# Gated-linear-attention stage: new placement of the per-tile state outer products and the modulation products in the tensor engine's loop

A Trainium2 kernel in raw Bass, reviewed for correctness before it was run.

## The reference

~~~python
import jax, jax.numpy as jnp
from jax import lax
import numpy as np
D_MODEL = 1024
BATCH = 1
SEQ = 1024
DEPTH = 1
DEC_BATCH = 8
DEC_SEQ = 8
PAST_LEN = 1024
PAGE_SIZE = 128
SB_HEADS = 8
SB_HEAD_DIM = 64
SB_WIDTH = SB_HEADS * SB_HEAD_DIM
SB_BLOCK = 128
SB_BIAS_INIT = -6.0
GLA_HEADS = 4
GLA_KEY_DIM = 64
GLA_VAL_DIM = 128
GLA_QK_WIDTH = GLA_HEADS * GLA_KEY_DIM
GLA_V_WIDTH = GLA_HEADS * GLA_VAL_DIM
GLA_GATE_RANK = 16
GLA_GATE_TEMP = 16.0
GLA_CHUNK = 16
MIX_WIDTH = SB_WIDTH + GLA_V_WIDTH
D_FF = 4 * D_MODEL
NORM_EPS = 1e-6
IN_SPLITS = (SB_WIDTH, SB_WIDTH, SB_WIDTH, GLA_QK_WIDTH, GLA_QK_WIDTH, GLA_V_WIDTH, GLA_V_WIDTH, GLA_GATE_RANK)
IN_WIDTH = 3 * SB_WIDTH + 2 * GLA_QK_WIDTH + 2 * GLA_V_WIDTH + GLA_GATE_RANK
kernel_name = "stickbreak_gla_hybrid_step"
def rms_norm(x, gain):
    xf = x.astype(jnp.float32)
    y = xf * lax.rsqrt(jnp.mean(xf * xf, axis=-1, keepdims=True) + NORM_EPS)
    return (y * gain.astype(jnp.float32)).astype(x.dtype)
def split_columns(p):
    parts, start = [], 0
    for w in IN_SPLITS:
        parts.append(p[..., start:start + w])
        start += w
    return parts
def sb_block(q, k, v, q_pos, k_pos, bias):
    z = (jnp.einsum("bqhd,bkhd->bhqk", q, k).astype(jnp.float32) * (SB_HEAD_DIM ** -0.5)
         + bias.astype(jnp.float32)[None, :, None, None])
    causal = (k_pos[None, :] < q_pos[:, None])[None, None]
    log_stay = jnp.where(causal, jax.nn.log_sigmoid(-z), 0.0)
    log_after = lax.cumsum(log_stay, axis=3, reverse=True) - log_stay
    w = jnp.where(causal, jnp.exp(jax.nn.log_sigmoid(z) + log_after), 0.0)
    return jnp.einsum("bhqk,bkhd->bqhd", w.astype(v.dtype), v)
def stick_breaking_attention(q, k, v, q_offset, bias):
    B, Tq, H, Dh = q.shape
    Tk = k.shape[1]
    blk = SB_BLOCK if Tq % SB_BLOCK == 0 else Tq
    n = Tq // blk
    k_pos = jnp.arange(Tk, dtype=jnp.int32)
    q_pos = (q_offset + jnp.arange(Tq, dtype=jnp.int32)).reshape(n, blk)
    qb = q.reshape(B, n, blk, H, Dh).transpose(1, 0, 2, 3, 4)
    ob = lax.map(lambda a: sb_block(a[0], k, v, a[1], k_pos, bias), (qb, q_pos))
    return ob.transpose(1, 0, 2, 3, 4).reshape(B, Tq, H, Dh)
def gla_chunked(q, k, v, log_a, s0):
    B, T, H, DK = q.shape
    DV = v.shape[-1]
    C = GLA_CHUNK if T % GLA_CHUNK == 0 else T
    n = T // C
    def blocks(t):
        return t.astype(jnp.float32).reshape(B, n, C, H, t.shape[-1]).transpose(0, 3, 1, 2, 4)
    qc = blocks(q) * (DK ** -0.5)
    kc, vc, ac = blocks(k), blocks(v), blocks(log_a)
    b = jnp.cumsum(ac, axis=3)
    b_end = b[:, :, :, -1:, :]
    q_dec = qc * jnp.exp(b)
    k_inv = kc * jnp.exp(-b)
    tri = jnp.tril(jnp.ones((C, C), dtype=bool))
    scores = jnp.where(tri, jnp.einsum("bhncd,bhnsd->bhncs", q_dec, k_inv), 0.0)
    o_intra = jnp.einsum("bhncs,bhnsv->bhncv", scores, vc)
    ds = jnp.einsum("bhncd,bhncv->nbhdv", kc * jnp.exp(b_end - b), vc)
    decay = jnp.exp(b_end[:, :, :, 0, :]).transpose(2, 0, 1, 3)
    def step(s, inp):
        dec, d = inp
        return dec[..., None] * s + d, s
    s_final, s_start = lax.scan(step, s0.astype(jnp.float32), (decay, ds))
    o_inter = jnp.einsum("bhncd,nbhdv->bhncv", q_dec, s_start)
    o = (o_intra + o_inter).transpose(0, 2, 3, 1, 4).reshape(B, T, H, DV)
    return o.astype(v.dtype), s_final
def hybrid_layer(x, c, k_past, v_past, gla_s0, q_offset, w_ada, b_ada, g_mix, w_in, b_sb,
                 w_gla_gate, b_gla_gate, g_gla_out, w_out, g_ffn, w_up, w_down):
    B, T, _ = x.shape
    mod = jax.nn.silu(c) @ w_ada + b_ada
    sh1, sc1, ga1, sh2, sc2, ga2 = [m[:, None, :] for m in jnp.split(mod, 6, axis=-1)]
    h = rms_norm(x, g_mix) * (1.0 + sc1) + sh1
    q_sb, k_sb, v_sb, q_g, k_g, v_g, r_g, a_low = split_columns(h @ w_in)
    q_sb = q_sb.reshape(B, T, SB_HEADS, SB_HEAD_DIM)
    k_sb = k_sb.reshape(B, T, SB_HEADS, SB_HEAD_DIM)
    v_sb = v_sb.reshape(B, T, SB_HEADS, SB_HEAD_DIM)
    k_all = k_sb if k_past is None else jnp.concatenate([k_past, k_sb], axis=1)
    v_all = v_sb if v_past is None else jnp.concatenate([v_past, v_sb], axis=1)
    o_sb = stick_breaking_attention(q_sb, k_all, v_all, q_offset, b_sb).reshape(B, T, SB_WIDTH)
    log_a = jax.nn.log_sigmoid((a_low @ w_gla_gate + b_gla_gate).astype(jnp.float32)) / GLA_GATE_TEMP
    o_g, s_new = gla_chunked(q_g.reshape(B, T, GLA_HEADS, GLA_KEY_DIM),
                             k_g.reshape(B, T, GLA_HEADS, GLA_KEY_DIM),
                             v_g.reshape(B, T, GLA_HEADS, GLA_VAL_DIM),
                             log_a.reshape(B, T, GLA_HEADS, GLA_KEY_DIM), gla_s0)
    o_g = rms_norm(o_g, g_gla_out).reshape(B, T, GLA_V_WIDTH) * jax.nn.silu(r_g)
    x = x + ga1 * (jnp.concatenate([o_sb, o_g], axis=-1) @ w_out)
    h2 = rms_norm(x, g_ffn) * (1.0 + sc2) + sh2
    x = x + ga2 * (jnp.square(jax.nn.relu(h2 @ w_up)) @ w_down)
    return x, k_sb, v_sb, s_new
def setup_inputs(seed: int = 0) -> dict:
    key = jax.random.key(seed)
    ks = jax.random.split(key, 24)
    n_pages = PAST_LEN // PAGE_SIZE
    n_used = DEC_BATCH * n_pages
    n_phys = n_used + max(1, n_used // 4)
    f32 = jnp.float32
    nrm = lambda k, s, sc: jax.random.normal(k, s, f32) * sc
    perm = jax.random.permutation(ks[7], n_phys)[:n_used].astype(jnp.int32)
    return {
        "x_prompt": nrm(ks[0], (BATCH, SEQ, D_MODEL), 1.0),
        "x_sample": nrm(ks[1], (DEC_BATCH, DEC_SEQ, D_MODEL), 1.0),
        "c_prompt": nrm(ks[2], (BATCH, D_MODEL), 1.0),
        "c_sample": nrm(ks[3], (DEC_BATCH, D_MODEL), 1.0),
        "cache_k": nrm(ks[4], (DEPTH, n_phys, PAGE_SIZE, SB_HEADS, SB_HEAD_DIM), 1.0),
        "cache_v": nrm(ks[5], (DEPTH, n_phys, PAGE_SIZE, SB_HEADS, SB_HEAD_DIM), 1.0),
        "state_gla": nrm(ks[6], (DEPTH, DEC_BATCH, GLA_HEADS, GLA_KEY_DIM, GLA_VAL_DIM), 0.3),
        "page_table": perm.reshape(DEC_BATCH, n_pages),
        "w_ada": nrm(ks[8], (DEPTH, D_MODEL, 6 * D_MODEL), 0.5 * D_MODEL ** -0.5),
        "b_ada": nrm(ks[9], (DEPTH, 6 * D_MODEL), 0.01),
        "g_mix": 1.0 + nrm(ks[10], (DEPTH, D_MODEL), 0.02),
        "w_in": nrm(ks[11], (DEPTH, D_MODEL, IN_WIDTH), D_MODEL ** -0.5),
        "b_sb": SB_BIAS_INIT + nrm(ks[20], (DEPTH, SB_HEADS), 0.5),
        "w_gla_gate": nrm(ks[12], (DEPTH, GLA_GATE_RANK, GLA_QK_WIDTH), GLA_GATE_RANK ** -0.5),
        "b_gla_gate": nrm(ks[13], (DEPTH, GLA_QK_WIDTH), 0.01),
        "g_gla_out": 1.0 + nrm(ks[14], (DEPTH, GLA_VAL_DIM), 0.02),
        "w_out": nrm(ks[15], (DEPTH, MIX_WIDTH, D_MODEL), MIX_WIDTH ** -0.5),
        "g_ffn": 1.0 + nrm(ks[16], (DEPTH, D_MODEL), 0.02),
        "w_up": nrm(ks[17], (DEPTH, D_MODEL, D_FF), D_MODEL ** -0.5),
        "w_down": nrm(ks[18], (DEPTH, D_FF, D_MODEL), D_FF ** -0.5),
        "g_final": 1.0 + nrm(ks[19], (D_MODEL,), 0.02),
    }
def reference(x_prompt, x_sample, c_prompt, c_sample, cache_k, cache_v, state_gla, page_table,
              w_ada, b_ada, g_mix, w_in, b_sb, w_gla_gate, b_gla_gate, g_gla_out, w_out,
              g_ffn, w_up, w_down, g_final):
    n_dec = x_sample.shape[0]
    past_len = page_table.shape[1] * cache_k.shape[2]
    xp, xs = x_prompt, x_sample
    kp_l, vp_l, sp_l, ks_l, vs_l, ss_l = [], [], [], [], [], []
    for l in range(DEPTH):
        wl = (w_ada[l], b_ada[l], g_mix[l], w_in[l], b_sb[l], w_gla_gate[l], b_gla_gate[l],
              g_gla_out[l], w_out[l], g_ffn[l], w_up[l], w_down[l])
        s0 = jnp.zeros((xp.shape[0], GLA_HEADS, GLA_KEY_DIM, GLA_VAL_DIM), jnp.float32)
        xp, kp, vp, sp = hybrid_layer(xp, c_prompt, None, None, s0, 0, *wl)
        k_past = cache_k[l][page_table].reshape(n_dec, past_len, SB_HEADS, SB_HEAD_DIM)
        v_past = cache_v[l][page_table].reshape(n_dec, past_len, SB_HEADS, SB_HEAD_DIM)
        xs, kn, vn, sn = hybrid_layer(xs, c_sample, k_past, v_past, state_gla[l], past_len, *wl)
        kp_l.append(kp); vp_l.append(vp); sp_l.append(sp)
        ks_l.append(kn); vs_l.append(vn); ss_l.append(sn)
    y_prompt = rms_norm(xp, g_final)
    y_sample = rms_norm(xs, g_final)
    return (y_prompt, y_sample, jnp.stack(kp_l), jnp.stack(vp_l), jnp.stack(sp_l),
            jnp.stack(ks_l), jnp.stack(vs_l), jnp.stack(ss_l))
_drawn_inputs = setup_inputs
def setup_inputs(seed=0):
    import zlib
    import numpy as np
    out = dict(_drawn_inputs(seed))
    spreads = {}
    factors = {'cache_k': 3.261,
     'b_sb': 7.384,
     'b_gla_gate': 8.0,
     'g_gla_out': 26.539,
     'g_ffn': 6.151,
     'g_final': 7.956}
    for name, (base, spread) in spreads.items():
        noise = np.random.default_rng([zlib.crc32(name.encode()), seed]).standard_normal(out[name].shape)
        drawn = base * np.exp(spread * noise) if base else spread * noise
        out[name] = __import__('jax').numpy.asarray(drawn.astype(out[name].dtype))
    for name, factor in factors.items():
        out[name] = (out[name] * factor).astype(out[name].dtype)
    return out
~~~

## The kernel before

This version passed the check below.

Parts that the change does not touch are left out, as marked.

~~~python
from contextlib import ExitStack, contextmanager
import concourse.bass as bass
from concourse import mybir
F32 = mybir.dt.float32
F32R = mybir.dt.float32r
BF16 = mybir.dt.bfloat16
ALU = mybir.AluOpType
ACT = mybir.ActivationFunctionType
P = 128
D = 1024
KD = D // P
TP = 1024
NSEQ, NEW = 8, 8
TS = NSEQ * NEW
T = TP + TS
NT = TP // P
PAGE = 128
NPAGE = 8
HEADS, HD = 8, 64
SB = HEADS * HD
GH, GK, GV = 4, 64, 128
RANK = 16
IN_W = 3 * SB + 2 * GH * GK + 2 * GH * GV + RANK
FF = 4096
EPS = 1e-6
GATE = 1.0 / 16.0
NEG = -1e30
BIG = 3e38
PANEL = 256
NMOD = 1 + NSEQ
CHUNKS = [(0, 384), (384, 384), (768, 320)]
SUB = 32
QUAD = 32
ROW_Q, ROW_K, ROW_V = 0, SB, 2 * SB
ROW_QG = 3 * SB
ROW_KG = ROW_QG + GH * GK
ROW_VG = ROW_KG + GH * GK
ROW_RG = ROW_VG + GH * GV
ROW_A = ROW_RG + GH * GV
LAST = IN_W - P
VEC_B = 2 * KD + 3
SH1, SC1, GA1, SH2, SC2, GA2 = range(6)
RAW_AT = 224992
GATED_AT = 186848
OUT_RAW1_AT, OUT_HI_AT, OUT_LO_AT, OUT_X_AT = 134912, 143104, 159488, 180224
X_BUFFER = [2, 3, 4, 5, 6, 7, 0, 1, 8]
X_AHEAD = 5
class Program:
    def __init__(self, nc, io, ctx):
        self.nc, self.io, self.ctx = nc, io, ctx
        self.offsets, self.names, self.kept = {}, {}, []
        self.psum = ctx.enter_context(nc.psum_tensor("psum", [P, 8, 512], F32))
# ... lines 53 to 64 left out
        self.projT = nc.dram_tensor("projT", [IN_W, T], F32, kind="Internal").ap()
        self.logdecay = nc.dram_tensor("logdecay", [P, 2, T], F32, kind="Internal").ap()
        self.vgnat = nc.dram_tensor("vgnat", [T, GH * GV], F32, kind="Internal").ap()
    def sb(self, name, shape, dt=F32, ctx=None):
        made = (ctx or self.ctx).enter_context(self.nc.sbuf_tensor(name, shape, dt))
# ... lines 70 to 87 left out
    def sem(self, name):
        return self.nc.alloc_semaphore(name=name)
# ... lines 90 to 142 left out
class FirstNorm:
    UNITS = [(c, k) for c in range(2) for k in range(KD)] + [(3, 0)] + [(2, k) for k in range(KD)]
    SAMPLES = 2 * KD
# ... lines 146 to 258 left out
def stage_start(g, w_in, n1):
    nc, io = g.nc, g.io
    NCH = 2 * D // 512
# ... lines 262 to 405 left out
def stage_project_in(g, w, hT_hi, hT_lo, n1, vst, ahead):
    nc, io = g.nc, g.io
    w_in = io["w_in"][0]
    PANELS = [(ROW_Q, PANEL), (ROW_Q + PANEL, PANEL), (ROW_K, PANEL), (ROW_K + PANEL, PANEL), (LAST, P),
# ... lines 410 to 412 left out
    NB = 6
    groups = [(p, m, c) for c in range(3) for p in range(2) for m in range(2)]
    groups += [(p, m, c) for p in range(2, AP) for m in range(2) for c in range(3)] + [(AP, 0, c) for c in range(3)]
    NF = len(groups)
# ... lines 417 to 421 left out
    GATES = [(m, c) for m in range(2) for c in range(3)]
    GATE_AT = NF + N9
    UNITS_AT = {1: [8, 9], 2: [10, 11, 12], 3: [13, 14, 15], 4: [16, 17, 18], 5: [19, 20, 21], 6: [22, 23, 24]}
    STATS_AT = {1: 8, 2: 6, 3: 7}
    turns = [(f, b) for f in range(4, 8) for b in range(3)]
    NU = len(turns)
# ... lines 428 to 664 left out
class PairOperands:
    LO, HI = slice(0, HD), slice(HD, P)
    def __init__(self, g, ctx):
# ... lines 668 to 676 left out
        self.scaled = g.sem("pa_q_scaled")
        self.s_v = g.sem("pa_v_loaded")
        self.s_b = g.sem("pa_bias_loaded")
        self.s_bz = g.sem("pa_bias_zeroed")
# ... lines 681 to 695 left out
    def load_values(self, sp):
        v = self.g.io["v_prompt"].rearrange("l b (n p) h d -> p (l b n) (h d)", p=P)
        for half in (slice(4, NT), slice(0, 4)):
            sp.dma_start(self.v[:, half, :], v[:, half, :]).then_inc(self.s_v, 16)
    def scale(self, pool, p, slot):
        pool.wait_ge(self.loaded[slot], 32 * (p // 2 + 1))
# ... lines 702 to 733 left out
class FirstSample:
    W_BYTES = 4 * KD * P
# ... lines 736 to 836 left out
def stage_project_gla_and_sample_attention(g, prompt, s_vl, ahead):
    nc, io = g.nc, g.io
    w_in = io["w_in"][0]
    TILES = [ROW_QG + i * P for i in range((ROW_VG - ROW_QG) // P)] + [ROW_RG + i * P for i in range((ROW_A - ROW_RG) // P)]
    assert len(TILES) == NSEQ
    NCOL = HEADS * NEW
    with ExitStack() as ctx:
# ... lines 844 to 881 left out
        s_k = [ahead.s_k, g.sem("sa_k1_loaded")]
        s_v = [g.sem(f"sa_v{i}_loaded") for i in range(2)]
        s_raw = [ahead.s_raw, g.sem("pg_raw1_loaded")]
        s_hi = ahead.s_hi
# ... lines 886 to 911 left out
        O, ZN = g.bank[6], g.bank[7]
        Z = g.psum[:, 4:6, :].rearrange("r b k -> r (b k)")
        TB = g.bank[0:2]
        DB = [g.bank[2], g.bank[3], g.bank[7]]
        with nc.Block() as block:
# ... lines 917 to 947 left out
            def _(pool):
# ... lines 949 to 966 left out
                def v_pages(s):
                    at_least(pool, s_pv, s - 1)
                    load_pages(g, pool, table, io["cache_v"], vpg[s % 2], s, s_v[s % 2])
                def low(i):
                    pool.wait_ge(s_hi, i + 1)
# ... lines 972 to 979 left out
            def _(pe):
# ... lines 981 to 1040 left out
                def values(s, slot, between):
# ... lines 1042 to 1050 left out
                    for p in range(4):
                        q = slice(p * QUAD, (p + 1) * QUAD)
                        pe.matmul(out[q], new[:, bass.ds(s * P + p * QUAD, QUAD)], vnew[:, p * P:(p + 1) * P],
                                  start=True, stop=False, skip_group_check=True)
                    pe.wait_ge(s_v[slot], s // 2 * 128 + 128)
                    for j in range(NPAGE):
                        for p in range(4):
# ... lines 1058 to 1227 left out
def stage_prompt_attention(g, ops, gated):
    QB = 4
    BLOCKS = [(1, j) for j in range(7, -1, -1)] + [(0, j) for j in range(3, -1, -1)]
    NB = len(BLOCKS)
    CARRY = [0, 1, 2, 3, 4, 5, 6, 7, 7, 8, 9, 10]
    NCARRY = 10
    NPAIR = HEADS // 2
    TOTAL = NPAIR * NB
    NZ, NA, NS, NW = 3, 3, 3, 3
    HALF = slice(0, HD), slice(HD, P)
# ... lines 1238 to 1255 left out
    with ExitStack() as ctx:
# ... lines 1257 to 1279 left out
        C, O = g.bank[6], g.bank[7]
        Z = g.psum
# ... lines 1282 to 1286 left out
        with g.nc.Block() as block:
# ... lines 1288 to 1305 left out
            def _(pe):
# ... lines 1307 to 1353 left out
                def multiply(u):
# ... lines 1355 to 1359 left out
                    if u == 0:
                        pe.wait_ge(ops.s_v, 32)
                    for h in range(2):
                        head = (2 * p + h) * HD
# ... lines 1364 to 1456 left out
def stage_gla(g, first_out, gated):
    nc, io = g.nc, g.io
    NSUB = P // SUB
    MID = SUB // 2 - 1
    QS = GK ** -0.5
    HALF = slice(0, GK), slice(GK, P)
    with ExitStack() as ctx:
# ... lines 1464 to 1504 left out
        NADA = 4 * D // 512
        SLOT = [4 + t for t in range(8)] + [t % 4 for t in range(8, 4 * NADA)]
        BEFORE = [max([u for u in range(t) if SLOT[u] == SLOT[t]], default=-1) for t in range(4 * NADA)]
# ... lines 1508 to 1540 left out
        s_f8 = g.sem("gl_last_fin_lo")
        s_v = [g.sem(f"gl_v{i}_loaded") for i in range(3)]
        s_vs = g.sem("gl_v_sample_loaded")
        s_eb = g.sem("gl_exp_bc")
# ... lines 1545 to 1551 left out
        KT, SC, OB, DS, OT, XP = g.bank[0], g.bank[1:3], g.bank[3:5], g.bank[5], g.bank[6], g.bank[0][:, 2 * P:4 * P]
        ADA = [g.bank[b] for b in (7, 6, 7, 7, 7, 7, 7, 7)]
# ... lines 1554 to 1560 left out
        with nc.Block() as block:
            @block.sync
            def _(sp):
                def load_v(i):
                    if i >= 3:
                        sp.wait_ge(s_ds, i - 2)
                        sp.wait_ge(s_oo, i - 1)
                    sp.dma_start(v[i % 3][:], g.vgnat[tile(i)]).then_inc(s_v[i % 3], 16)
                def load_r(n):
                    if n >= 3:
# ... lines 1571 to 1586 left out
                for n in range(N9):
                    if 0 < n < NADA - 2:
                        weights(4 * (n + 2))
                        weights(4 * (n + 2) + 1)
                    if n + 2 < NT:
                        load_v(n + 2)
                    if n < NADA - 2:
                        weights(4 * (n + 2) + 2)
                        weights(4 * (n + 2) + 3)
                    if 3 <= n + 2 < N9:
                        load_r(n + 2)
                sp.wait_ge(s_am, 4 * NADA)
                sp.dma_start(first[:], io["w_out"][0][:, 0:PANEL].rearrange("(k p) c -> p k c", p=P)).then_inc(first_out.s_loaded, 16)
                sp.wait_ge(s_qd, 3 * NT)
# ... lines 1601 to 1644 left out
            def _(act):
# ... lines 1646 to 1715 left out
                for n in range(N9):
# ... lines 1717 to 1721 left out
                    norms(n)
                    if 0 < n < NADA - 1:
                        ada_rows(n + 1)
                    if n + 1 < N9:
# ... lines 1726 to 1737 left out
            def _(dve):
# ... lines 1739 to 1792 left out
                    dve.tensor_tensor(kend[:, :, P:TP], kend[:, :, P:TP], k[:, :, P:TP], ALU.mult).then_inc(s_rk, 1)
                def keys(i):
                    for m in range(2):
                        dve.wait_ge(s_E, 2 * i + m + 1)
                        dve.scalar_tensor_tensor(out=ki[i % 2][:, m], in0=ki[i % 2][:, m], scalar=BIG,
                                                 in1=k[:, m:m + 1, tile(i)].to_broadcast([P, NSUB, P]),
                                                 op0=ALU.min, op1=ALU.mult).then_inc(s_ki, 1)
                    if i >= 2:
                        dve.wait_ge(s_oo, i)
                    if i == 0:
                        dve.wait_ge(s_a, 5)
                    if i == 1:
                        dve.wait_ge(s_re, 2)
                    dve.wait_ge(s_eb, i + 1)
                    dve.scalar_tensor_tensor(out=qdec[i % 2][:], in0=eb[i % 2][:], scalar=QS, in1=q[:, :, tile(i)],
                                             op0=ALU.mult, op1=ALU.mult).then_inc(s_qd, 1)
                    for h in range(2):
                        dve.scalar_tensor_tensor(out=qi[i % 2][HALF[h], :, h, :], in0=nx[HALF[h], :, tile(i)], scalar=QS,
                                                 in1=q[HALF[h], :, tile(i)], op0=ALU.mult, op1=ALU.mult).then_inc(s_qd, 1)
                def scores(i):
                    rows = size(i)
                    s = SC[i % 2][0:rows].rearrange("k (h t) -> k h t", h=GH)[:, :, 0:rows]
                    p = pt[i % 2][0:rows, :, 0:rows]
                    dve.wait_ge(s_sc, i + 1)
                    if i >= 2:
                        dve.wait_ge(s_oo, i - 1)
                    dve.tensor_scalar(p, s, BIG, -BIG, ALU.min, ALU.max).then_inc(s_cl, 1)
                    dve.wait_ge(s_cl, i + 1)
                    if i == 0:
                        dve.wait_ge(s_c, 11)
                    mask = (tri[:] if i else tri8).rearrange("k (o t) -> k o t", o=1).to_broadcast([rows, GH, rows])
                    dve.tensor_tensor(p, p, mask, ALU.mult).then_inc(s_pt, 1)
                def gate_exponent(i):
                    w = size(i)
                    x = sr[i % 2][:, :, 0:w]
                    dve.wait_ge(s_se, 4 * i + 3)
                    dve.scalar_tensor_tensor(out=x, in0=rg[i % 3][:, :, 0:w], scalar=0.0, in1=x, op0=ALU.min,
                                             op1=ALU.subtract).then_inc(s_sd, 1)
                def gate(i):
                    x = sr[i % 2][:, :, 0:size(i)]
                    dve.wait_ge(s_se, 4 * i + 4)
                    dve.tensor_tensor(x, x, rg[i % 3][:, :, 0:size(i)], ALU.mult).then_inc(s_sm, 1)
                def gated_output(i):
                    w = size(i)
                    dve.wait_ge(s_ot, i + 1)
                    if i >= 2:
                        dve.wait_ge(s_fl, i - 1)
                    x = sr[i % 2][:, :, 0:w]
                    dve.wait_ge(s_sm, i + 1)
                    dve.scalar_tensor_tensor(out=fin[i % 2][:, :, 0:w], in0=OT[:].rearrange("v (h t) -> v h t", h=GH)[:, :, 0:w],
                                             scalar=g.vecT[:, 18:19], in1=x, op0=ALU.mult,
                                             op1=ALU.mult).then_inc(s_fin, 1)
                def state(i):
                    dve.wait_ge(s_ds, i + 1)
                    if i == 0:
                        dve.wait_ge(s_a, 6)
                    at_least(dve, s_st, 4 * i)
                    for h in range(GH):
                        r = HALF[h % 2]
                        dve.scalar_tensor_tensor(out=st[r, h, :], in0=st[r, h, :], scalar=dec[r, h // 2, i:i + 1],
                                                 in1=DS[r, h * GV:(h + 1) * GV], op0=ALU.mult, op1=ALU.add).then_inc(s_st, 1)
                def mask_keys(q_):
                    at_least(dve, s_xp, q_ - 1)
                    dve.wait_ge(s_kn, 1)
                    dve.tensor_scalar(kem[q_ % 2][:, :], kns[:], rowm[:, q_:q_ + 1], None, ALU.mult).then_inc(s_km, 1)
                def sample_state(q_):
                    dve.wait_ge(s_xp, q_ + 1)
                    for h in range(GH):
                        r = HALF[h % 2]
                        c0 = h // 2 * GV
                        dve.scalar_tensor_tensor(out=s0[r, q_, h, :], in0=s0[r, q_, h, :], scalar=dec[r, h // 2, NT + q_:NT + q_ + 1],
                                                 in1=XP[r, c0:c0 + GV], op0=ALU.mult, op1=ALU.add).then_inc(s_x, 1)
                scores(0)
                for n in range(N9 + 1):
                    if 0 < n < NADA:
                        ada_mod(n)
                    if n == NADA - 1:
                        scale_gain(dve, g, g.mul2, SC2, KD)
                    if n < NT:
                        keys(n)
                    if n == 0:
                        masked_queries()
                    if n + 1 < NT:
                        key_distances(n + 1)
                    if n == 0:
                        rest_distances()
                    if n > 0:
                        gate(n - 1)
                    if n > 1:
                        sample_state(n - 2)
                    if 0 < n <= NT:
                        state(n - 1)
                    if n < N9:
                        gate_exponent(n)
                    if n == 0:
                        ada_mod(0)
                        rest_kend()
                    if 1 <= n <= NSEQ:
                        mask_keys(n - 1)
                    if n > 0:
                        gated_output(n - 1)
                    if n + 1 < N9:
                        scores(n + 1)
                    if n == NT - 1:
                        dve.wait_ge(s_kt, N9)
                        first_out.split_lo(dve)
                dve.wait_ge(s_fh, N9)
                dve.tensor_tensor(g.op_lo[:, GH:2 * GH, tile(NT - 1)], fin[NT % 2], g.op_hi[:, GH:2 * GH, tile(NT - 1)],
                                  ALU.subtract).then_inc(s_f8, 1)
            @block.tensor
            def _(pe):
                def turn_keys(n):
                    rows = size(n)
                    if n > 0:
                        pe.wait_ge(s_kn, n)
                    if n == 2:
                        pe.wait_ge(s_rk, 1)
                    if n > 2:
                        pe.wait_ge(s_x, 1 + 4 * (n - 2))
                    for m in range(2):
                        last = pe.transpose(KT[0:rows, m * P:(m + 1) * P], kend[:, m, tile(nth(n))], g.ident[:])
                    last.then_inc(s_kt, 1)
                def score(n):
                    at_least(pe, s_pt, n - 1)
                    if n > 0:
                        i = nth(n)
                        pe.wait_ge(s_qd, 3 * i + 3)
                        out = SC[n % 2][:].rearrange("k (m h t) -> k m h t", m=2, h=2)
                        for m in range(2):
                            for b in range(NSUB):
                                c = slice(b * SUB, (b + 1) * SUB)
                                last = pe.matmul(out[:, m, :, c], ki[i % 2][:, m, b, :], qi[i % 2][:, m, :, c],
                                                 start=True, stop=True)
                    else:
                        out = SC[0][0:TS].rearrange("k (m h t) -> k m h t", m=2, h=2)
                        for m in range(2):
                            last = pe.matmul(out[:, m, :, 0:TS], kinv[:, m, :], qs[:, m], start=True, stop=True)
                    last.then_inc(s_sc, 1)
                def output(n):
                    rows, i = size(n), nth(n)
                    o = OB[n % 2][0:rows, :]
                    at_least(pe, s_on, n - 1)
                    pe.wait_ge(s_pt, n + 1)
                    if n > 0:
                        pe.wait_ge(s_v[i % 3], 16 * (i // 3 + 1))
                    else:
                        pe.wait_ge(s_vs, 16)
                    vn = v[i % 3] if n else vs
                    for h in range(GH):
                        last = pe.matmul(o[:, h * GV:(h + 1) * GV], pt[n % 2][0:rows, h, 0:rows], vn[0:rows, h * GV:(h + 1) * GV],
                                         start=(h == 0), stop=False, skip_group_check=True)
                    if n > 0:
                        if i > 0:
                            pe.wait_ge(s_st, 4 * i)
                        for m in range(2):
                            last = pe.matmul(o[:, 2 * m * GV:(2 * m + 2) * GV], qdec[i % 2][:, m, :], st[:, 2 * m:2 * m + 2, :],
                                             start=False, stop=True, skip_group_check=True)
                    else:
                        pe.wait_ge(gated.s_s0, 64)
                        pe.wait_ge(s_d, 11)
                        for m in range(2):
                            for s in range(NSEQ):
                                half, nth_ = s % 2, s // 2
                                s = NSEQ // 2 * half + nth_
                                r = slice(TS // 2 * half, TS // 2 * (half + 1))
                                last = pe.matmul(o[r, 2 * m * GV:(2 * m + 2) * GV], qm[:, m, s, r], s0[:, s, 2 * m:2 * m + 2, :],
                                                 start=False, stop=(nth_ == NSEQ // 2 - 1), skip_group_check=True)
                    last.then_inc(s_oo, 1)
                def outer(i):
                    pe.wait_ge(s_kn, i + 2)
                    if i > 0:
                        pe.wait_ge(s_st, 4 * i)
                    for m in range(2):
                        last = pe.matmul(DS[:, 2 * m * GV:(2 * m + 2) * GV], kn[i % 2][:, m * P:(m + 1) * P],
                                         v[i % 3][:, 2 * m * GV:(2 * m + 2) * GV], start=True, stop=True)
                    last.then_inc(s_ds, 1)
                def turn_out(n):
                    rows = size(n)
                    pe.wait_ge(s_on, n + 1)
                    if n == 0:
                        pe.wait_ge(s_ae, 2)
                    at_least(pe, s_fin, n)
                    for h in range(GH):
                        last = pe.transpose(OT[:, h * P:h * P + rows], on[n % 2][0:rows, h, :], g.ident[0:rows, 0:rows])
                    last.then_inc(s_ot, 1)
                def ada(i, quarters):
                    for m in quarters:
                        t = 4 * i + m
                        if t < 8:
                            pe.wait_ge(gated.s_w, 8 * 16)
                        else:
                            pe.wait_ge(s_wa[SLOT[t]], 16 * SLOT[:t + 1].count(SLOT[t]))
                        condition(pe, g, ADA[i], wa[SLOT[t]], m % 2 * 4, 4, slice(m // 2 * 256, (m // 2 + 1) * 256)).then_inc(s_am, 1)
                def turn_ada(i):
                    pe.wait_ge(s_ar, i + 1)
                    turn_rows(pe, g, ADA[i], 0, arow[i % 2]).then_inc(s_at, 1)
                def sample_outer(q_):
                    pe.wait_ge(s_km, q_ + 1)
                    pe.wait_ge(s_x, 1 + 4 * q_)
                    pe.wait_ge(s_kn, min(q_ + 3, N9))
                    for m in range(2):
                        for h in range(2):
                            head, c0 = 2 * m + h, m * GV
                            last = pe.matmul(XP[HALF[h], c0:c0 + GV], kem[q_ % 2][:, head * GK:(head + 1) * GK],
                                             vs[:, head * GV:(head + 1) * GV], start=True, stop=True, skip_group_check=True)
                    last.then_inc(s_xp, 1)
                ada(0, range(4))
                pe.wait_ge(s_d, 9)
                turn_keys(0)
                score(0)
                ada(1, (0, 1))
                turn_ada(0)
                turn_keys(1)
                ada(1, (2, 3))
                score(1)
                for n in range(N9):
                    output(n)
                    if 0 < n < NADA - 1:
                        pe.wait_ge(s_ae, n + 1)
                        ada(n + 1, (0, 1))
                    if n > 0:
                        outer(n - 1)
                    if 0 < n < NADA - 1:
                        ada(n + 1, (2, 3))
                    if n > 0:
                        turn_out(n - 1)
                    if 0 < n < NT:
                        turn_keys(n + 1)
                        score(n + 1)
                    if n + 1 < NADA:
                        turn_ada(n + 1)
                    if n > 0:
                        sample_outer(n - 1)
                pe.wait_ge(first_out.s_lo, 1)
                pe.wait_ge(s_fl, 4)
                first_out.products(pe, 0, range(0, 4))
                turn_out(NT)
                first_out.products(pe, 0, range(4, KD))
                first_out.products(pe, 1, range(0, 4))
    return s_out
class SecondNorm:
    def __init__(self, g, ctx):
        self.g = g
        self.rb = g.sb("n2_rstd", [P, T], ctx=ctx)
        self.s_rb = g.sem("n2_rstd_done")
        self.s_ln = g.sem("n2_ln")
        self.s_xn = g.sem("n2_normed")
        self.s_hi = g.sem("n2_hi")
        self.s_md = g.sem("n2_modulated")
        self.s_lop = g.sem("n2_pool_lo")
        self.s_lod = g.sem("n2_dve_lo")
        self.s_sn = g.sem("n2_sample_steps")
    def buffers(self, xn, mod):
        self.xn, self.mod = xn, mod
    def piece(self, j):
        c, k = divmod(j, KD)
        t0, tw = CHUNKS[c]
        return k, slice(t0, min(t0 + tw, TP)), min(tw, TP - t0)
    def rstd(self, act, c, bank):
        t0, tw = CHUNKS[c]
        act.activation(self.rb[:, t0:t0 + tw], bank[:, 0:tw], ACT.Ln, scale=1.0 / D, bias=self.g.eps[:]).then_inc(self.s_ln, 1)
        act.wait_ge(self.s_ln, c + 1)
        act.activation(self.rb[:, t0:t0 + tw], self.rb[:, t0:t0 + tw], ACT.Exp, scale=-0.5).then_inc(self.s_rb, 1)
    def normed(self, dve, j):
        g = self.g
        k, cols, w = self.piece(j)
        dve.wait_ge(self.s_rb, j // KD + 1)
        if j >= 4:
            if j % 2:
                dve.wait_ge(self.s_lod, j // 2 - 1)
            else:
                dve.wait_ge(self.s_md, j // 2 - 1)
        if j % 2:
            dve.scalar_tensor_tensor(out=self.xn[j % 4][:, 0:w], in0=g.x1T[:, k, cols], scalar=g.mul2[:, k, 0:1],
                                     in1=self.rb[:, cols], op0=ALU.mult, op1=ALU.mult).then_inc(self.s_xn, 1)
        else:
            dve.tensor_tensor(self.xn[j % 4][:, 0:w], g.x1T[:, k, cols], self.rb[:, cols], ALU.mult).then_inc(self.s_xn, 1)
    def high(self, act, j):
        g = self.g
        k, cols, w = self.piece(j)
        act.wait_ge(self.s_xn, j + 1)
        if j % 2:
            act.activation(g.op_hi[:, k, cols], self.xn[j % 4][:, 0:w], ACT.Identity, bias=g.mod(SH2, k)).then_inc(self.s_hi, 1)
            return
        if j >= 4:
            act.wait_ge(self.s_lop, j // 2 - 1)
        for out, done in ((g.op_hi[:, k, cols], self.s_hi), (self.mod[j // 2 % 2][:, 0:w], self.s_md)):
            act.activation(out, self.xn[j % 4][:, 0:w], ACT.Identity, scale=g.mul2[:, k, 0:1], bias=g.mod(SH2, k)).then_inc(done, 1)
    def low_dve(self, dve, j):
        g = self.g
        k, cols, w = self.piece(j)
        dve.wait_ge(self.s_hi, j + 1)
        dve.scalar_tensor_tensor(out=g.op_lo[:, k, cols], in0=self.xn[j % 4][:, 0:w], scalar=g.mod(SH2, k),
                                 in1=g.op_hi[:, k, cols], op0=ALU.add, op1=ALU.subtract).then_inc(self.s_lod, 1)
    def low_pool(self, pool, j):
        g = self.g
        k, cols, w = self.piece(j)
        pool.wait_ge(self.s_md, j // 2 + 1)
        pool.tensor_tensor(g.op_lo[:, k, cols], self.mod[j // 2 % 2][:, 0:w], g.op_hi[:, k, cols], ALU.subtract).then_inc(self.s_lop, 1)
    def samples(self, dve, xsn):
        g = self.g
        rows = lambda a: a.rearrange("p k (s o) -> p k s o", o=1).to_broadcast([P, KD, NSEQ, NEW])
        seqs = xsn.rearrange("p k (s t) -> p k s t", s=NSEQ)
        hi, lo = g.op_hi[:, :, TP:T], g.op_lo[:, :, TP:T]
        rstd = self.rb[:, TP:T].rearrange("p (o t) -> p o t", o=1).to_broadcast([P, KD, TS])
        dve.wait_ge(self.s_rb, 3)
        dve.tensor_tensor(xsn, g.x1T[:, :, TP:T], rstd, ALU.mult).then_inc(self.s_sn, 1)
        dve.wait_ge(self.s_sn, 1)
        dve.tensor_tensor(seqs, seqs, rows(g.mul2[:, :, 1:NMOD]), ALU.mult).then_inc(self.s_sn, 1)
        dve.wait_ge(self.s_sn, 2)
        dve.tensor_tensor(seqs, seqs, rows(g.modT[:, SH2 * KD:(SH2 + 1) * KD, 1:NMOD]), ALU.add).then_inc(self.s_sn, 1)
        dve.wait_ge(self.s_sn, 3)
        dve.tensor_copy(hi, xsn).then_inc(self.s_sn, 1)
        dve.wait_ge(self.s_sn, 4)
        dve.tensor_tensor(lo, xsn, hi, ALU.subtract).then_inc(self.s_sn, 1)
    def wait_chunk(self, pe, c):
        pe.wait_ge(self.s_lop, 4 * c + 4)
        pe.wait_ge(self.s_lod, 4 * c + 4)
        if c == 2:
            pe.wait_ge(self.s_sn, 5)
def stage_project_out_and_norm(g, w, w_mlp, n2, s_states, first):
    nc, io = g.nc, g.io
    w_out = io["w_out"][0]
    xp = io["x_prompt"][0]
    xs = io["x_sample"].rearrange("s t d -> (s t) d")
    NC = len(CHUNKS)
    NP = D // PANEL
    NL = NC * NP
    with ExitStack() as ctx:
        buffers = [g.sb(f"out_x{i}", [P, D], ctx=ctx) for i in range(9)]
        assert g.offsets["out_x0"] == OUT_X_AT
        x = first.x + [buffers[X_BUFFER[i]][:] for i in range(X_AHEAD, 9)]
        tmp = [g.sb(f"out_tmp{i}", [P, TS], ctx=ctx) for i in range(2)]
        sq = [g.sb(f"out_sq{i}", [P, CHUNKS[0][1]], ctx=ctx) for i in range(2)]
        ones = g.sb("out_ones", [P, P], ctx=ctx)
        halves = [x[i][:, h * 512:h * 512 + 384] for i in range(3) for h in range(2)]
        n2.buffers(halves[0:4], halves[4:6])
        s_x = first.s_x + [g.sem(f"out_x{i}_loaded") for i in range(X_AHEAD, 9)]
        s_c = g.sem("out_ones_set")
        s_xt = g.sem("out_x_transposed")
        s_xc = g.sem("out_x_copied")
        s_mm = first.s_mm
        s_ev = g.sem("out_added")
        s_tm = g.sem("out_sample_scaled")
        s_sq = g.sem("out_squared")
        s_ss = g.sem("out_squares_summed")
        groups = [(c, k) for c in range(NC) for k in range(KD)]
        NG = len(groups)
        def normed_at(j):
            return [] if j < 10 or j >= NG or not 2 <= j % KD < 6 else [j - KD - 2 + j % KD - 2, j - KD - 2 + j % KD - 1]
        with nc.Block() as block:
            @block.sync
            def _(sp):
                def panel(l):
                    p = l % NP
                    sp.dma_start(w.raw[l % 2][:], w_out[:, p * PANEL:(p + 1) * PANEL].rearrange("(k p) c -> p k c", p=P)).then_inc(w.loaded[l % 2], 16)
                for i in (6, 7, 5):
                    if i == 5:
                        sp.wait_ge(s_states[1], 4 * 16)
                    sp.dma_start(x[i], xp[i * P:(i + 1) * P]).then_inc(s_x[i], 16)
                sp.dma_start(x[8][0:TS], xs).then_inc(s_x[8], 16)
                for l in range(2, NL):
                    sp.wait_ge(w.lo_done, l - 1)
                    panel(l)
                for p in range(2):
                    sp.wait_ge(w.lo_done, NL - 1 + p)
                    w_mlp.load(sp, io["w_up"][0], slice(p * PANEL, (p + 1) * PANEL), p)
            @block.gpsimd
            def _(pool):
                def lo(l):
                    pool.wait_ge(w.hi_done, l + 1)
                    pool.tensor_tensor(w.lo[l % 2][:], w.raw[l % 2][:], w.hi[l % 2][:], ALU.subtract).then_inc(w.lo_done, 1)
                pool.wait_ge(s_states[1], 4 * 16)
                pool.memset(ones[:], 1.0).then_inc(s_c, 1)
                pool.wait_ge(w.lo_done, 2)
                for j in range(NG):
                    for piece in normed_at(j):
                        if piece % 2 == 0:
                            n2.low_pool(pool, piece)
                    if j % 2 and j // 2 + 2 < NL:
                        lo(j // 2 + 2)
                w_mlp.first_lo(pool)
            @block.scalar
            def _(act):
                def round_hi(l):
                    act.wait_ge(w.loaded[l % 2], 16 * (l // 2 + 1))
                    if l >= 2:
                        act.wait_ge(s_mm, 2 * (l - 1))
                    act.copy(w.hi[l % 2][:], w.raw[l % 2][:]).then_inc(w.hi_done, 1)
                def copy_turn(j):
                    c, k = groups[j]
                    t0, tw = CHUNKS[c]
                    act.wait_ge(s_xt, j + 1)
                    act.copy(g.x1T[:, k, t0:t0 + tw], g.bank[3 + j % 2][:, 0:tw]).then_inc(s_xc, 1)
                round_hi(1)
                act.wait_ge(s_states[0], 4 * 16)
                for j in range(2):
                    copy_turn(j)
                for j, (c, k) in enumerate(groups):
                    t0, tw = CHUNKS[c]
                    if j % 2 and j // 2 + 2 < NL:
                        round_hi(j // 2 + 2)
                    if j == NG - 3:
                        act.wait_ge(s_mm, NG - 2)
# ... lines 2197 to 2281 left out
PRODUCTS = [
# ... lines 2283 to 2290 left out
NPROD = len(PRODUCTS)
SUMMED = [i for i, p in enumerate(PRODUCTS) if len(p[2]) == 2]
SINGLE = [i for i, p in enumerate(PRODUCTS) if len(p[2]) == 1]
HALF_T = T // 2
QUARTER_T = T // 4
def stage_mlp_and_final(g, w, h_hi, h_lo, n2):
    nc, io = g.nc, g.io
    w_up, w_down = io["w_up"][0], io["w_down"][0]
    NPAIR = FF // PANEL
    UPG = 6
    NUP = UPG * NPAIR
    NSUM = len(SUMMED)
    NTS = 3
    CHUNK = [4, 4, 4, 3]
    items = [(n, i) for n in range(len(CHUNK)) for i in range(NPROD)]
    NI = len(items)
    ITG = 8
    LAST = NI
    NH = HALF_T
    NQ = QUARTER_T
    with ExitStack() as ctx:
# ... lines 2312 to 2323 left out
        aT = nc.dram_tensor("mlp_aT", [NPROD, NPAIR, P, NH], F32, kind="Internal").ap()
        a_last = nc.dram_tensor("mlp_a_last", [P, 2, T], F32, kind="Internal").ap()
# ... lines 2326 to 2329 left out
        T_RAW = [g.over("mlp_t_raw0", S4, F32, n2.rb), t_raw1, g.over("mlp_t_raw2", S4, F32, h_hi, S4)]
        T_LO = [four(g.over("mlp_t_lo0", S4, F32R, n2.rb)), four(g.over("mlp_t_lo1", S4, F32R, aq[0])), four(flat_h[:, S4:2 * S4])]
        T_HI = [t_hi0[:], four(flat_h[:, 0:S4]), four(flat_h[:, 2 * S4:3 * S4])]
# ... lines 2333 to 2335 left out
        QUADS = [{(1, 1): quad(place("even11", w.raw[0], 0)), (0, 0): quad(place("even00", w.raw[1], 0)), (0, 1): quad(last_w),
# ... lines 2337 to 2339 left out
        S_HI = [t[:].rearrange("p k c -> p (k c)") for t in w.hi]
        S_LO = [t[:].rearrange("p k c -> p (k c)") for t in w.lo]
        S_RAW = [g.over(f"mlp_s_raw{i}", W4, F32, w.lo[i]) for i in range(2)]
# ... lines 2343 to 2378 left out
        LASTD = [(c, m) for c in range(3) for m in range(KD)]
# ... lines 2380 to 2817 left out
OUTS = [("y_prompt", (1, TP, D)), ("y_sample", (NSEQ, NEW, D)),
# ... lines 2819 to 2822 left out
INS = ["x_prompt", "x_sample", "c_prompt", "c_sample", "cache_k", "cache_v", "state_gla", "page_table", "w_ada", "b_ada",
       "g_mix", "w_in", "b_sb", "w_gla_gate", "b_gla_gate", "g_gla_out", "w_out", "g_ffn", "w_up", "w_down", "g_final"]
def kernel(**inputs):
# ... lines 2826 to 2830 left out
    for name in INS:
        a = np.ascontiguousarray(inputs[name])
        arrays[f"in_{name}"] = a
        io[name] = nc.dram_tensor(f"in_{name}", a.shape, mybir.dt.from_np(a.dtype), kind="ExternalInput").ap()
    for name, shape in OUTS:
        io[name] = nc.dram_tensor(name, shape, F32, kind="ExternalOutput").ap()
# ... lines 2837 to 2840 left out
~~~

## The change

The change shortens the recurrent chain in `stage_gla`. The key-value outer product of tile `n` is issued at the end of trip `n`, as soon as its transposed keys are copied, instead of in the middle of trip `n + 1`. The vector engine can then update the running state earlier. The modulation products, no longer split around the outer product, run as one group of four, and `outer` gets its own wait for the value tile because it no longer follows the `output` call that waited for it.

~~~diff
--- before.py
+++ after.py
@@ -1959,8 +1959,9 @@
                                                  start=False, stop=(nth_ == NSEQ // 2 - 1), skip_group_check=True)
                     last.then_inc(s_oo, 1)
                 def outer(i):
                     pe.wait_ge(s_kn, i + 2)
+                    pe.wait_ge(s_v[i % 3], 16 * (i // 3 + 1))
                     if i > 0:
                         pe.wait_ge(s_st, 4 * i)
                     for m in range(2):
                         last = pe.matmul(DS[:, 2 * m * GV:(2 * m + 2) * GV], kn[i % 2][:, m * P:(m + 1) * P],
@@ -2008,13 +2009,9 @@
                 for n in range(N9):
                     output(n)
                     if 0 < n < NADA - 1:
                         pe.wait_ge(s_ae, n + 1)
-                        ada(n + 1, (0, 1))
-                    if n > 0:
-                        outer(n - 1)
-                    if 0 < n < NADA - 1:
-                        ada(n + 1, (2, 3))
+                        ada(n + 1, range(4))
                     if n > 0:
                         turn_out(n - 1)
                     if 0 < n < NT:
                         turn_keys(n + 1)
@@ -2022,8 +2019,10 @@
                     if n + 1 < NADA:
                         turn_ada(n + 1)
                     if n > 0:
                         sample_outer(n - 1)
+                    if n < NT:
+                        outer(n)
                 pe.wait_ge(first_out.s_lo, 1)
                 pe.wait_ge(s_fl, 4)
                 first_out.products(pe, 0, range(0, 4))
                 turn_out(NT)
~~~

## The check

The check is the build for the chip, then a run in the instruction-level simulator with its race detector on. The run must end, and the outputs must be finite and agree with the reference within bounds. The ways it can end:

A. it passes
B. a data race: two accesses to the same memory (SBUF, PSUM or DRAM) that nothing orders, a PSUM bank conflict among them
C. a semaphore race: a wait that different increments can meet, or an increment or clear that is not ordered with a wait and can change what the wait sees
D. deadlock or hang: instructions wait on each other for ever, whether the build finds the cycle, the simulator stops, or the run times out
E. NaN or inf turns up in an output or on the way
F. wrong values: finite, but they differ from the reference by more than the check allows
G. a read of memory that was never written or still holds another tile's data, or an access out of bounds
H. the build refuses the kernel: no space, an operand or instruction that the hardware rules do not allow, or a check of the builder such as low-precision accumulation
I. the chip stops the program with an error

## The review, before the run

**Order of PE work.** Before, trip `n` ran `output(n)`, then `outer(n - 1)`. Now `outer(n)` ends trip `n`, so `outer(i)` is issued before `output(i + 1)`. Both belong to tile `i`, since `output(n)` uses `i = nth(n)`, which is `n - 1` for prompt tiles.

**`v[i % 3]`.** Safe. `outer(i)` now waits `s_v[i % 3]` to `16 * (i // 3 + 1)`. `load_v(i + 3)` waits `s_ds` at `i + 1` and `s_oo` at `i + 2`, so it follows both readers. No later increment can meet the earlier wait.

**`kn[i % 2]`.** `outer(i)` waits `s_kn` at `i + 2`. `turn_keys(i + 1)` precedes it, before the loop for `i = 0` and in the same trip for 1 to 7. For `n >= 1`, `sample_outer(n - 1)` just before already waits `min(n + 2, 9)`, the same count.

**`DS`, bank 5.** `outer(i)` waits `s_st` at `4 * i`, so `state(i - 1)` has finished reading the bank. `state(i)` waits `s_ds` at `i + 1`. Safe.

**Deadlock.** At the end of PE trip `n`, `outer(n)` needs `state(n - 1)` in DVE trip `n`. The visible waits on the tensor engine before that are `s_oo >= n`, `s_xp >= n - 1` and `s_ds >= n`. All come from PE trips up to `n - 1`. The SP loads for tile `n` were issued two trips earlier. The `ada` weights need only counts of earlier trips. No cycle appears.

**`ada`.** The wait `s_ae >= n + 1` still precedes all four quarters, and `turn_ada(n + 1)` still follows them. Safe.

**`st`, the running state.** This deserves the least trust.
- The reader is `output(n)`: `qdec[i % 2][:, m, :], st[:, 2 * m:2 * m + 2, :]`. It must see the state after tiles 0 to `i - 1`. Its wait `s_st >= 4 * i` gives only a lower bound.
- The writer is DVE `state(i)`: `out=st[r, h, :], in0=st[r, h, :]`, in place and single-buffered. Its waits are `s_ds >= i + 1`, `s_st >= 4 * i` and, once, `s_a`.

Nothing in `state(i)` names `s_oo`. Before the change the write-after-read order was implicit: `output(i + 1)`, then `outer(i)` on the same in-order engine, then `s_ds`, then `state(i)`. With `outer(i)` ahead of `output(i + 1)`, `s_ds = i + 1` no longer says that `output(i + 1)` has read `st`.

Trip 1 shows it. PE ends trip 0 with `outer(0)`, giving `s_ds = 1`, then starts `output(1)`, which reads the initial `st` with no `s_st` wait because `i == 0`. DVE trip 1 reaches `state(0)` and overwrites `st`.

Earlier DVE waits could supply the edge indirectly:
- `keys(n)` waits `s_oo` only for `n >= 2`, and only to `n`, which covers `output(n - 1)`. The needed value is `n + 1`.
- `scores(n)` waits `s_sc >= n + 1`, met by `score(n)` in PE trip `n - 1`, or before the loop for `n = 1`.
- `gated_output(n - 2)` waits `s_ot >= n - 1`, from PE trip `n - 1`.
- `sample_state(n - 2)` waits `s_xp >= n - 1`, also from trip `n - 1`.
- `gate(n - 1)` waits `s_se >= 4 * n`, from a scalar-engine exponential whose placement is left out. It would help only if that exponential followed `norms(n)`, an unlikely place for work on tile `n - 1`.

The same gap recurs for tiles 0 to 7. The engines run independently unless a semaphore orders them (the Trainium skill, "Trainium Architecture — The Big Picture"). A race detector should report the PE read against the DVE write even if the timing happens to be kind. Without it, a tile's own contribution would be added twice to its output, or the decay applied early.

**Shapes, build and numerics.** No operand, dtype or allocation changes. The final state in `st` is unaffected, since the updates stay in order.

Chances: A 7%, B 86%, C 2%, D 2%, E 0.5%, F 2%, G 0.3%, H 0.1%, I 0.1%.

Forecast: B

## The result

The version failed with a data race.

~~~text
RaceCondition: Single-core race (core 0)
WRITE(gl_state) without proper synchronization with prior op READ(gl_state) which is PE instruction #4027, but this WRITE is only synchronized with PE instructions through #4022.
Prior Instruction I-10010 :  PE Matmult out=[dt.float32@psum_set+2048:[[4096, 128], [1, 256]]] in=[dt.float32@gl_state_set:[[512, 128], [1, 256]], dt.float32@gl_qdec0_set:[[256, 128], [1, 128]]] start_tensor_calc=False stop_tensor_calc=True tile_size=(128, 128) tile_position=(0, 0) 
Current Instruction I-9611 : DVE TensorScalarPtr wait:S[gl_act_pre]>=6 out=[dt.float32@gl_state_set:[[512, 64], [1, 128]]] in=[dt.float32@gl_state_set:[[512, 64], [1, 128]], dt.float32@gl_dec_set:[[32, 64], [1, 1]], dt.float32@psum_set+2560:[[4096, 64], [1, 128]]] op0=AluOpType.mult reverse0=False op1=AluOpType.add reverse1=False apply_transpose=False is_tensor_scalar_addr=False is_scalar_tensor_tensor=True is_tensor_tensor_scan=False negate_second_output=False  update:S[gl_state_updated]++1
~~~

## The repair

A later version passed the same check. Against the failing version:

~~~diff
--- before.py
+++ after.py
@@ -1838,18 +1838,19 @@
                     if i >= 2:
                         dve.wait_ge(s_fl, i - 1)
                     x = sr[i % 2][:, :, 0:w]
                     dve.wait_ge(s_sm, i + 1)
                     dve.scalar_tensor_tensor(out=fin[i % 2][:, :, 0:w], in0=OT[:].rearrange("v (h t) -> v h t", h=GH)[:, :, 0:w],
                                              scalar=g.vecT[:, 18:19], in1=x, op0=ALU.mult,
                                              op1=ALU.mult).then_inc(s_fin, 1)
                 def state(i):
                     dve.wait_ge(s_ds, i + 1)
+                    dve.wait_ge(s_oo, i + 2)
                     if i == 0:
                         dve.wait_ge(s_a, 6)
                     at_least(dve, s_st, 4 * i)
                     for h in range(GH):
                         r = HALF[h % 2]
                         dve.scalar_tensor_tensor(out=st[r, h, :], in0=st[r, h, :], scalar=dec[r, h // 2, i:i + 1],
                                                  in1=DS[r, h * GV:(h + 1) * GV], op0=ALU.mult, op1=ALU.add).then_inc(s_st, 1)
                 def mask_keys(q_):
                     at_least(dve, s_xp, q_ - 1)
~~~

## Why

The fault is a lost write-after-read order on `st`, which the old order of the tensor engine's loop had supplied without any wait naming it.

**The reader.** `output(n)` for a prompt tile `i = n - 1` multiplies `qdec[i % 2][:, m, :]` by `st[:, 2 * m:2 * m + 2, :]`. It must see the state after tiles 0 to `i - 1`.

**The writer.** `state(i)`, in DVE trip `i + 1`, updates `st` in place. Its waits are `dve.wait_ge(s_ds, i + 1)`, `s_a` once, and its own `s_st`.

**Before the change.** PE trip 1 ran `output(1)`, then `outer(0)`. PE matmuls complete in program order, so `s_ds = 1` also meant that `output(1)` had read `st`.

**After it.** `if n < NT: outer(n)` ends trip `n`, so `outer(0)` comes before `output(1)`. Now `s_ds = 1` says nothing about `output(1)`, and `state(0)` may write while that read is outstanding. `output(1)` has no `s_st` wait, because `i` is 0.

**The message.** The addresses count fp32 elements.
- The prior instruction writes `psum_set+2048`, which is 4 × 512: bank 4, that is `OB[1]`, so `n` is odd. It reads `gl_qdec0` and the first 256 columns of `gl_state`, which makes it the `m = 0` matmul.
- The current instruction reads `psum_set+2560`, bank 5, which is `DS`. It covers 64 partitions and 128 columns at offset 0: head 0. Its `wait:S[gl_act_pre]>=6` fits `dve.wait_ge(s_a, 6)`, which in the printed code only `state(0)` has, and `gl_dec_set` is read at column 0. So the write is `state(0)`, in DVE trip 1.
- The gap from #4022 to #4027 fits the code. If #4022 is the last matmul of `outer(0)`, the four per-head matmuls of `output(1)` are #4023 to #4026 and its `m = 0` state matmul is #4027. This assumes that separate waits are not numbered.

The earlier visible DVE waits of trip 1 give nothing later. `keys(1)` skips its `s_oo` wait, since that needs `i >= 2`.

**The repair.** It adds one line, `dve.wait_ge(s_oo, i + 2)`, to `state`. `output` raises `s_oo` once per call, on its last matmul, so `output(i + 1)` brings it to `i + 2`. That last matmul is the `m = 1` read of `st`, so both reads are done.

This is a cure and not a silencing, because the write now waits for the readers themselves. It closes no cycle: `output(i + 1)` needs `scores(i + 1)` and `state(i - 1)`, both issued in DVE trip `i`, before the new wait. The passing run agrees.

Nothing else differs. The moved `outer`, its `s_v` wait and `ada(n + 1, range(4))` all stay, so none of them was wrong in itself. The `s_ds` wait also stays; in this order `s_oo >= i + 2` already implies it.

**Not settled.** The tool message names one pair. By the visible code the same gap exists for tiles 1 to 7, but no run shows it, and the placement of the `s_se` increments is left out. Whether any simulated value would have come out wrong is not shown either.

## On a chip

The fault is real on a chip: the architecture page of the Trainium skill says the engines run in parallel, synchronise only through semaphores, and that unsynchronised access to the same memory is a hazard. By the code, an early `state(i)` would let `output(i + 1)` multiply by a state already decayed and carrying tile `i`'s own outer product, giving wrong values that nothing in the printed code would report. Whether the timing would let the vector engine win was not run.

## The review in hindsight

The review was right, and named the very pair the tool reported. The deciding step was to ask what `s_ds` still proves after the move: "With `outer(i)` ahead of `output(i + 1)`, `s_ds = i + 1` no longer says that `output(i + 1)` has read `st`." It then listed visible earlier DVE waits with their counts and found that `keys(n)` reaches only `n` where `n + 1` is needed. That is the `i + 2` of the repair.

One statement is loose: "a tile's own contribution would be added twice to its output". The outer product is not causally masked, and its keys carry the decay to the end of the tile, so the extra term would also include later tokens and would carry other weights than the intra-tile term. This does not touch the forecast.

## What to carry to other kernels

When an instruction that raises a semaphore is moved earlier on its engine, list what its count used to prove about instructions that stood before it and now stand after it. Check each waiter on that semaphore, and the work ordered behind it, for writes to any buffer that those instructions read, in-place updates of single buffers above all: waiting for the input to be ready does not show that the old contents have been read. Where no other wait orders such a write, give it its own wait on the reader's semaphore, with a count that is reached after every one of the reads has completed; here the last matmul's count serves because matmuls complete in program order.
